# A change to a kernel

A Trainium2 kernel in raw Bass. Each change is traced through the code before it is run; then its result is given, and at the end why.

## The inputs

From the reference program:

~~~python
D_MODEL = 1024
BATCH = 1
SEQ = 256
DEPTH = 2
MIX_W = D_MODEL // 4
N_BRANCH = 4
CHUNK = 64
EPS = 1e-6
ROPE_BASE = 10000.0
CONV_K = 4
RET_HEADS = 4
RET_DK = MIX_W // RET_HEADS
RET_DV = MIX_W // RET_HEADS
SSD_HEADS = 4
SSD_P = MIX_W // SSD_HEADS
SSD_N = 128
SSD_GROUPS = 2
SSD_CONV_CH = MIX_W + 2 * SSD_GROUPS * SSD_N
GLA_HEADS = 4
GLA_DK = MIX_W // (2 * GLA_HEADS)
GLA_DV = MIX_W // GLA_HEADS
GLA_RANK = 16
GLA_TAU = 16.0
ML_HEADS = 4
ML_DK = MIX_W // ML_HEADS
ML_DV = MIX_W // ML_HEADS
D_FF = 2816
N_EXPERTS = 8
TOP_K = 2
EXPERT_FF = 2816
IN_SIZES = (
    MIX_W, MIX_W, MIX_W, MIX_W,
    MIX_W, SSD_CONV_CH, SSD_HEADS,
    GLA_HEADS * GLA_DK, GLA_HEADS * GLA_DK, MIX_W, MIX_W, GLA_RANK,
    2 * MIX_W, MIX_W, MIX_W, ML_HEADS, ML_HEADS,
    N_BRANCH * D_MODEL,
)
IN_COLS = sum(IN_SIZES)
Q_BLOCK = 128
NEG_INF = -1e30
MLA_HEADS = 8
QK_NOPE = 64
QK_ROPE = 32
V_HEAD = 64
Q_LORA = 256
KV_LORA = 128
ROPE_THETA = 10000.0
POOL_GROUPS = 4
def setup_inputs(seed=0):
    out = dict(first_inputs(seed))
    for name, value in second_inputs(seed + 1).items():
        if name != "x":
            out[name + "_2"] = value
    return out
def setup_inputs(seed=0):
    import zlib
    import numpy as np
    out = dict(_drawn_inputs(seed))
    spreads = {}
    factors = {'ret_norm_g': 4.864,
     'gla_norm_g': 2.789,
     'ml_conv_b': 3.07,
     'ml_b_i': 64.0,
     'ml_norm_g': 8.0,
     'g_cq_2': 5.71,
     'g_ckv_2': 3.471}
    for name, (base, spread) in spreads.items():
        noise = np.random.default_rng([zlib.crc32(name.encode()), seed]).standard_normal(out[name].shape)
        drawn = base * np.exp(spread * noise) if base else spread * noise
        out[name] = jnp.asarray(drawn.astype(out[name].dtype))
    for name, factor in factors.items():
        out[name] = (out[name] * factor).astype(out[name].dtype)
    return out
~~~

## The kernel

This version passes the check below. Parts that the changes do not touch are left out, as marked.

~~~python
import math
import numpy as np
from contextlib import ExitStack
import concourse.bass as bass
from concourse import mybir
F32 = mybir.dt.float32
F32R = mybir.dt.float32r
I32 = mybir.dt.int32
U32 = mybir.dt.uint32
ALU = mybir.AluOpType
ACT = mybir.ActivationFunctionType
AX = mybir.AxisListType
P = 128
STEP, LINE = 8, 16
T = 2
S = T * P
D = 1024
KD = D // P
EPS = 1e-6
HEAD_ROWS = 4
ROOT_SCALE = (1024.0 / 27.0) ** 2
ROOT_SEED = float(0x5F3759DF - 2 ** 31)
NH = 4
# ... lines 24 to 70 left out
    half = 32
# ... lines 72 to 196 left out
        self.index = {j: n for n, j in enumerate(jobs)}
# ... lines 198 to 203 left out
def build(nc, a, out):
# ... lines 205 to 210 left out
    with ctx:
        def in_lines(stack, name, shape, dt):
            tensor = stack.enter_context(nc.sbuf_tensor(name, shape, dt))
            if -(-math.prod(shape[1:]) // STEP) * STEP % LINE:
                stack.enter_context(nc.sbuf_tensor(name + "_rest", [P, STEP], F32))
            return tensor
        def sb(name, shape, dt=F32):
            return in_lines(ctx, name, shape, dt)
        def sem(name):
            return ctx.enter_context(nc.semaphore(name))
        ring = sb("ring", [P, 2, SLOTW])
        x = sb("x", [P, T, D])
        with ExitStack() as xn_memory:
            xn = xn_memory.enter_context(nc.sbuf_tensor("xn", [P, T, D], F32))
# ... lines 225 to 229 left out
        with ExitStack() as expert_rows:
            expert_rows.enter_context(nc.sbuf_tensor("pre_gain", [P, D], F32))
            ys_hi = expert_rows.enter_context(nc.sbuf_tensor("ys_hi", [P, D], F32R))
        merged = sb("merged", [P, T, D])
        gates = sb("gates", [P, 2, T, D])
# ... lines 235 to 238 left out
        gain = sb("gain", [P, D])
# ... lines 240 to 243 left out
        small = sb("small", [P, 160])
# ... lines 245 to 249 left out
        bc = sb("bc", [P, 2, 148])
# ... lines 251 to 253 left out
        gT = sb("gT", [P, S])
        table = sb("table", [1, MAXPASS + 2], I32)
        quad_rows = nc.dram_tensor("quad_rows", (4, T, P), F32).ap()
        with ExitStack() as mixers_memory:
            def mix(name, shape, dt=F32):
                return in_lines(mixers_memory, name, shape, dt)
            u_ret = mix("u_ret", [P, T, 1024])
# ... lines 261 to 264 left out
            probs = mix("probs", [P, NH, 384])
# ... lines 266 to 300 left out
        ident, tri, ones, after = const("ident"), const("tri"), const("ones"), const("after")
# ... lines 302 to 317 left out
        ssq, rstd, ssq_half = small[:, 0:2], small[:, 2:4], small[:, 136:140]
        ssq_gained, rstd_out, m_out, h_out, t_out = (small[:, 140 + 2 * n:142 + 2 * n] for n in range(5))
        hs, hr = small[:, 4:12], small[:, 12:20]
        dA = small[:, 20:28]
        e_tok, nb_tok = small[:, 28:36], small[:, 36:44]
# ... lines 323 to 331 stand in the diff
        eq, at_, tmp16 = (g1[:, 128 + 16 * n:144 + 16 * n].rearrange("p (t e) -> p t e", t=T) for n in range(3))
# ... lines 333 to 356 left out
        conv_b, conv_c, conv_x, convT = ch_in[:, 0:2], ch_in[:, 2:4], ch_in[:, 4:6], conv[:, 0:2]
# ... lines 358 to 376 left out
        pb = [ctx.enter_context(nc.psum_tensor(f"pb{n}", [P, 512], F32)) for n in range(4)]
        mb_all = ctx.enter_context(nc.psum_tensor("mb", [P, 4, 512], F32))
        mb = [mb_all[:, n] for n in range(4)]
# ... lines 380 to 384 left out
        squares, xn_ready = sem("squares"), sem("xn_ready")
        cq_in, first_hi, first_lo = sem("cq_in"), sem("first_hi"), sem("first_lo")
        ffn_x, down_read, tile_norm, hT_turned, second_turned = (sem(s) for s in (
            "ffn_x", "down_read", "tile_norm", "hT_turned", "second_turned"))
        half_ready, half_turned, tile_down = sem("half_ready"), sem("half_turned"), sem("tile_down")
        half_squares, narrow_in = sem("half_squares"), sem("narrow_in")
# ... lines 391 to 397 stand in the diff
        cums_mm, g_ready, e_ready, xs_mm, xdt_ready = (sem(s) for s in ("cums_mm", "g_ready", "e_ready", "xs_mm", "xdt_ready"))
# ... lines 399 to 429 left out
        pooled_mm, pooled_ready, poolT_mm, poolT_ready, convT_ready = (sem(s) for s in (
# ... lines 431 to 437 left out
        for L in range(2):
            BK.append(Banks(bank_jobs1(), *base, 0))
            base = BK[-1].end
        for L in range(2):
# ... lines 442 to 444 left out
        MIX, FFN = [0] * 4, [0] * 3
        for L in range(4):
# ... lines 447 to 526 left out
        for L in range(2):
# ... lines 528 to 636 left out
        def _(sp):
# ... lines 638 to 640 left out
            for item in items:
# ... lines 642 to 662 left out
                if item[0] == "up":
                    l = item[1]
                    sp.wait_ge(xn_ready, T * (6 + 4 * l))
# ... lines 666 to 679 left out
            for i in range(T):
                sp.wait_ge(xn_ready, T * LAST_NORM + i + 1)
# ... lines 682 to 684 left out
        def _(pool):
            def low_parts(lo, hi):
                for m in range(lo, hi):
                    pool.wait_ge(w_hi_ready, m + 1)
                    for half in range(2):
                        cols = slice(half * PIECE // 2, (half + 1) * PIECE // 2)
# ... lines 691 to 698 stand in the diff
            for L in range(2):
                o = HEAD_ROWS + 50 * L
# ... lines 701 to 716 left out
            def load_gain(n, src):
                place, landed, _, former = GAINS[n]
                if n == 6:
                    pool.wait_ge(x_ready, 3 * T)
                elif former is not None:
                    pool.wait_ge(xn_ready, T * (former + 1))
                pool.dma_start(place, src.partition_broadcast(P)).then_inc(landed, 16)
# ... lines 724 to 729 stand in the diff
                for n, name in enumerate(("ret_norm_g", "ssd_norm_g", "gla_norm_g", "ml_norm_g")):
                    pool.dma_start(ygain[:, n * MW:(n + 1) * MW], a[name][L].partition_broadcast(P)).then_inc(ygain_in, 16)
# ... lines 732 to 741 left out
            pool.wait_ge(xn_ready, T * 4)
# ... lines 743 to 750 left out
            for l in range(2):
# ... lines 752 to 754 left out
                pool.wait_ge(xn_ready, T * (n + 1))
# ... lines 756 to 769 left out
                for lo, hi in ((16, 24), (26, 30), (32, 40), (42, 50)):
                    low_parts(MIX[L] + lo, MIX[L] + hi)
# ... lines 772 to 777 stand in the diff
            mm, turn = nc.tensor.matmul, nc.tensor.transpose
            def weights(key):
# ... lines 780 to 969 left out
            def mixers(L):
# ... lines 971 to 992 left out
                for h in range(NH):
# ... lines 994 to 999 left out
                    mm(m[:, S:S + P], ident, const("negmask"), start=False, stop=True).then_inc(seg_mm, 1)
# ... lines 1001 to 1173 left out
            def experts():
# ... lines 1175 to 1181 left out
                mm(mb[3][:, 0:NE], ones, both[:, 1], start=False, stop=True).then_inc(ranks_mm, 1)
# ... lines 1183 to 1241 left out
                mm(mb[2][:, 0:1], ident, scratch[:, 0:1], start=True, stop=True).then_inc(moe_mm, 1)
# ... lines 1243 to 1245 left out
            def x_turn(l, i, half):
                n = 5 + 4 * l
                if i == 0:
                    bank = open_bank(BK[2 + l], ("xturn", i, half))
# ... lines 1250 to 1256 stand in the diff
            def first_proj(l, i, bank, ks):
                lo, n, _ = CHUNKS2[0]
# ... lines 1259 to 1265 left out
            def tile_starts(l):
# ... lines 1267 to 1271 left out
                else:
                    pe.wait_ge(x_ready, 2 * T)
# ... lines 1274 to 1357 left out
            def mixers2(l):
                L = 2 + l
                B = BK[L]
# ... lines 1361 to 1368 stand in the diff
                for g in range(4):
# ... lines 1370 to 1378 left out
                for kk in range(2):
                    for i in range(T):
                        turn(mb[1][:, kk * S + i * P:kk * S + (i + 1) * P], lat[:, i, kk * P:(kk + 1) * P], ident)
                for i in range(T):
                    turn(mb[2][:, i * P:(i + 1) * P], lat[:, i, MW:MW + P], ident)
# ... lines 1384 to 1390 stand in the diff
                split_chunk2(L, 3)
                pe.wait_ge(pooled_ready, l + 1)
# ... lines 1393 to 1466 left out
            for L in range(2):
# ... lines 1468 to 1470 left out
                if L == 0:
                    pe.wait_ge(rows_in, ROWS_ALL)
                    turn(mb[0][:, 0:P], rows, ident).then_inc(rows_turned, 1)
# ... lines 1474 to 1526 left out
        def _(act):
            f = nc.scalar.activation
            def square_tile(i, ready):
                act.wait_ge(*ready)
                f(gates[:, 0, i, :], x[:, i, :], ACT.Square, accum_out=ssq[:, i:i + 1]).then_inc(squares, 1)
            def x_turned(L, i, half):
                if i:
                    act.wait_ge(second_turned, 2 * (L - 2) + half + 1)
                else:
                    act.wait_ge(filled, BK[L].filled(("xturn", i, half)))
                f(hT[:, 4 * half:4 * half + 4, i * P:(i + 1) * P], turn_bank(i, half).rearrange("p (k s) -> p k s", k=4),
                  ACT.Copy).then_inc(hT_turned, 1)
            def x_high(L, i, half):
                f(hT_hi[:, 4 * half:4 * half + 4, i * P:(i + 1) * P], turn_bank(i, half).rearrange("p (k s) -> p k s", k=4),
                  ACT.Copy).then_inc(hT_hi_ready, 1)
            def square_sums(n, ready):
                if n:
                    act.wait_ge(xn_ready, T * n)
                for i in range(T):
                    act.wait_ge(*ready(i))
# ... lines 1547 to 1553 stand in the diff
                for i in range(T):
                    for h in range(2):
                        bank_square(h, i, pb[2 * i + h], (tile_down, u + 1) if i == 0 else place_used(FFN[u] + ALL_PIECES - 1))
            def empty(B, job, *moves):
                act.wait_ge(filled, B.filled(job))
                for dst, src, fn, sc in moves:
                    ins = f(dst, src, fn, scale=sc)
                ins.then_inc(act_emptied, 1)
# ... lines 1562 to 1565 left out
            def turned_early(L, dst):
                B = BK[L]
                for k in range(2):
                    bank = pb[B.index[("turn", 8 + k)] % 4]
                    act.wait_ge(half_turned, 2 * L + k + 1)
                    f(dst[:, 2 * k:2 * k + 2, :].rearrange("p k s -> p (k s)"), bank[:], ACT.Copy).then_inc(act_emptied, 1)
# ... lines 1572 to 1610 left out
            def high_parts(lo, hi):
                for m in range(lo, hi):
# ... lines 1613 to 1617 left out
                    f(w_hi[:, m % NPIECE], src, ACT.Copy).then_inc(w_hi_ready, 1)
            made = [0]
            def high_to(m):
                high_parts(made[0], m)
                made[0] = m
            def hT_high(L, qs=range(4)):
# ... lines 1624 to 1632 stand in the diff
            def gate(L, b, h, tiles=range(T)):
                B = BK[L]
                if b >= 2:
# ... lines 1636 to 1643 stand in the diff
                empty(B, job, (yT[:, b % 2].rearrange("p k s -> p (k s)"), pb[B.index[job] % 4][:], ACT.Copy, 1.0))
            def mixers(L):
                M0, M = MIX[L], MIX[L] + HEAD_PIECES
# ... lines 1647 to 1660 left out
                if L == 0:
                    act.wait_ge(perch_ready, 3)
                    f(ea, bc[:, :, 4:8], ACT.Exp).then_inc(ea_ready, 1)
                act.wait_ge(sp_abs, L + 1)
                f(sp_tmp[1], sp_tmp[0], ACT.Exp, scale=-1.0).then_inc(sp_exp, 1)
# ... lines 1666 to 1680 left out
                f(gT[:], mb[0][:, 0:S], ACT.Copy, scale=-1.0 / 16.0).then_inc(g_ready, 1)
                high_to(M + 14)
                for h in range(NH):
# ... lines 1684 to 1686 left out
                    f(probs[:, h, :], mb[h][:, 0:384], ACT.Exp).then_inc(seg_exp, 1)
# ... lines 1688 to 1693 left out
                for h in range(NH):
                    act.wait_ge(ml_arg, 4 * L + h + 1)
                    f(probs[:, h, :], probs[:, h, :], ACT.Exp, scale=-1.0).then_inc(ml_exp, 1)
# ... lines 1697 to 1727 left out
            def ffn(u):
# ... lines 1729 to 1731 left out
                for c in range(NF + 1):
                    g = u * NF + c
                    if c:
                        high_to(F + min(pieces(c) + 3, ALL_PIECES))
                        act.wait_ge(ht_mm, g)
                        if c == NF:
                            for i in range(T):
# ... lines 1739 to 1742 left out
                                f(fhT_hi[:, :, it], mb[2][:].rearrange("p (k s) -> p k s", k=2)[:, :, it],
                                  ACT.Copy).then_inc(ht_hi if i else first_hi, 1)
                        else:
                            f(fhT_hi[:].rearrange("p k s -> p (k s)"), mb[2][:], ACT.Copy).then_inc(ht_hi, 1)
                    if c < NF:
# ... lines 1748 to 1750 left out
                        for i in range(T):
# ... lines 1752 to 1757 left out
                            f(fsg[:, i, :], chunk_sums(u, c, i)[:, 0:FC], ACT.Silu, scale=rstd[:, i:i + 1]).then_inc(silu_done, 1)
            def experts():
# ... lines 1760 to 1762 left out
                def rows_high(passed):
                    act.wait_ge(e_used, passed * ALL_PIECES + NPIECE)
                    act.wait_ge(selT_ready, passed + 1)
                    for h in range(2):
                        f(ys_hi[:, h * 512:(h + 1) * 512], mb[h][:], ACT.Copy, scale=slot_weight).then_inc(ys_hi_ready, 1)
                with act.Fori(0, n_pass) as t:
                    def high_parts(lo, hi):
                        for n in range(lo, hi):
# ... lines 1771 to 1774 left out
                            f(w_hi[:, n % NPIECE], expert_piece(c, q), ACT.Copy).then_inc(e_hi_ready, 1)
                    def gathered(half):
                        act.wait_ge(gather_mm, 2 * t + half + 1)
                        f(xg_hi[:, 4 * half:4 * half + 4], mb[2 + half][:].rearrange("p (k s) -> p k s", k=4), ACT.Copy).then_inc(xg_hi_ready, 1)
# ... lines 1779 to 1785 left out
                    for c in range(NF + 1):
                        if c:
# ... lines 1788 to 1790 left out
                            f(fhT_hi[:, :, 0:P], mb[3][:, 0:2 * P].rearrange("p (k s) -> p k s", k=2), ACT.Copy).then_inc(e_ht_hi, 1)
# ... lines 1792 to 1797 left out
            def evac2(L, c):
                B = BK[L]
                flat2 = lambda t_: t_.rearrange("p b s -> p (b s)")
                for j, spec in enumerate(CHUNKS2[c][2]):
                    job = ("proj", c, j)
                    bank = pb[B.index[job] % 4]
                    if spec[0] == "ch":
                        dst = {CB: conv_b, CC: conv_c, CX: conv_x}[spec[1][0][0]]
                        empty(B, job, (flat2(dst), bank[:], ACT.Copy, 1.0))
# ... lines 1807 to 1813 stand in the diff
                    for i, (lo, hi) in enumerate(((0, P), (P, 384))):
                        c = 2 * hh + i
                        f(probs[:, hh, lo:hi], mb[hh][:, lo:hi], ACT.Exp, bias=nmx[:, c:c + 1], scale=(NOPE + ROPE) ** -0.5,
                          accum_out=sums[:, c:c + 1]).then_inc(att_exp, 1)
            def y_high(dst, src):
                f(dst, src, ACT.Copy).then_inc(mT_hi_ready, 1)
            def turned_high(L, job, dst):
                act.wait_ge(filled, BK[L].filled(job))
                y_high(dst, pb[BK[L].index[job] % 4][:].rearrange("p (k s) -> p k s", k=2))
            def mixers2(l):
# ... lines 1824 to 1837 stand in the diff
                high_to(M + 12)
                act.wait_ge(latT_mm, l + 1)
                f(cqT.rearrange("p b s -> p (b s)"), mb[1][:], ACT.Copy)
# ... lines 1841 to 1843 left out
                f(kT[NOPE:NOPE + ROPE], mb[2][0:ROPE, S:2 * S].unsqueeze(1).to_broadcast([ROPE, AH, S]), ACT.Copy).then_inc(latT_ready, 1)
# ... lines 1845 to 1871 left out
                act.wait_ge(convT_ready, 2 * l + 1)
# ... lines 1873 to 1878 stand in the diff
                ins.then_inc(qrT_ready, 1)
# ... lines 1880 to 1894 left out
                for n in range(2):
# ... lines 1896 to 1902 stand in the diff
                square_sums(2 * L, lambda i: (x_in[i], 16) if L == 0 else (x_ready, i + 1))
                for q in range(4):
                    high_to(MIX[L] + (2, 2, 3, 4)[q])
# ... lines 1906 to 1918 left out
                else:
# ... lines 1920 to 1924 left out
                    act.wait_ge(xn_ready, T * 4)
# ... lines 1926 to 1954 stand in the diff
                bank_square(*out(0, 0))
# ... lines 1956 to 1967 left out
        def _(v):
            tt, ts, stt, cp = nc.vector.tensor_tensor, nc.vector.tensor_scalar, nc.vector.scalar_tensor_tensor, nc.vector.tensor_copy
            chain = [0]
            def link(ins):
                chain[0] += 1
                ins.then_inc(dve_step, 1)
                v.wait_ge(dve_step, chain[0])
            def acted(B, job):
                v.wait_ge(act_emptied, B.emptied(job)[1])
            def rsqrt(r, m, done=None):
                t = r_tmp[:, 0:m.shape[1]]
                link(ts(r.bitcast(I32), m.bitcast(I32), -0.5, ROOT_SEED, ALU.mult, ALU.add))
                link(tt(t, r, r, ALU.mult))
                link(tt(t, t, m, ALU.mult))
                link(stt(out=t, in0=t, scalar=-10.0 / 3.0, in1=t, op0=ALU.add, op1=ALU.mult))
                link(stt(out=r, in0=t, scalar=5.0, in1=r, op0=ALU.add, op1=ALU.mult))
                link(tt(t, r, r, ALU.mult))
                link(tt(t, t, m, ALU.mult))
                ins = stt(out=r, in0=t, scalar=-64.0 / 3.0, in1=r, op0=ALU.add, op1=ALU.mult)
                if done is None:
                    link(ins)
# ... lines 1989 to 1998 stand in the diff
                link(stt(out=t, in0=r, scalar=r, in1=m, op0=ALU.mult, op1=ALU.mult))
                link(stt(out=t, in0=t, scalar=-10.0 / 3.0, in1=t, op0=ALU.add, op1=ALU.mult))
                link(stt(out=r, in0=t, scalar=5.0, in1=r, op0=ALU.add, op1=ALU.mult))
                link(stt(out=t, in0=r, scalar=r, in1=m, op0=ALU.mult, op1=ALU.mult))
                link(stt(out=r, in0=t, scalar=-64.0 / 3.0, in1=r, op0=ALU.add, op1=ALU.mult))
            def gains_landed(n):
                place, landed, count, _ = GAINS[n]
# ... lines 2006 to 2014 stand in the diff
                        op1=ALU.mult).then_inc(xn_ready, 1)
# ... lines 2016 to 2027 left out
            def softplus(L):
# ... lines 2029 to 2035 left out
                stt(out=sp_tmp[0], in0=X, scalar=-1.0, in1=X, op0=ALU.mult, op1=ALU.max).then_inc(sp_abs, 1)
            def softplus_end(L, part):
# ... lines 2038 to 2049 left out
                else:
# ... lines 2051 to 2054 left out
                    stt(out=X, in0=q, scalar=2.0, in1=X, op0=ALU.mult, op1=ALU.add).then_inc(soft_ready, 1)
# ... lines 2056 to 2117 left out
            def gla_factors(L, half):
# ... lines 2119 to 2125 left out
                tt(conv[:, 4 * half:4 * half + 4], gla_e, ch_in[:, 10:11].to_broadcast([P, 4, S]), ALU.mult).then_inc(gla_kq, 1)
            def gla_put_levels(L, rnd):
# ... lines 2128 to 2130 left out
                else:
                    dst = probs[:].rearrange("p h (a i) -> p h a i", i=P)[:, :, 0:3:2, :]
# ... lines 2133 to 2140 left out
            def mixers(L):
# ... lines 2142 to 2151 left out
                if L == 0:
# ... lines 2153 to 2156 left out
                    cp(bc[:, :, 20:148], mb[1][:, 0:2 * P].rearrange("p (l n) -> p l n", l=2)).then_inc(perch_ready, 1)
                    cp(bc[:, :, 0:20], mb[1][:, 2 * P:2 * P + 40].rearrange("p (l n) -> p l n", l=2)).then_inc(perch_ready, 1)
# ... lines 2159 to 2238 left out
                for h in range(NH):
# ... lines 2240 to 2243 left out
                    ts(probs[:, h, S:384], mb[h][:, S:384], e_tok[:, 4 + h:5 + h], 0.0, ALU.subtract, ALU.max).then_inc(ml_arg, 1)
# ... lines 2245 to 2318 left out
            def row_factors(n, u):
                v.wait_ge(squares, T * (n + 1))
                link(ts(r_in, ssq, ROOT_SCALE / D, ROOT_SCALE * EPS, ALU.mult, ALU.add))
                rsqrt(rstd, r_in, (rstd_ready, u + 1))
            def post_mixers(n, L):
                B = BK[L]
                g, g_next = gains_landed(n), gains_landed(n + 1)
                cols = [slice(h * 512, (h + 1) * 512) for h in range(2)]
# ... lines 2327 to 2337 stand in the diff
                            link(stt(out=merged[:, i, cols[1]], in0=bank(1, i), scalar=r, in1=g[:, cols[1]], op0=ALU.mult, op1=ALU.mult))
                            ins = tt(xv, xv, merged[:, i, cols[1]], ALU.add)
# ... lines 2340 to 2346 left out
                        tt(merged[:, i, cols[h]], xv, g_next[:, cols[h]], ALU.mult).then_inc(half_ready, 1)
                    v.wait_ge(half_ready, 4 * L + 2 * i + 2)
                    ts(t_out[:, i:i + 1], rstd_out[:, i:i + 1], 1.0, None, ALU.mult).then_inc(xn_ready, 1)
                v.wait_ge(xn_ready, T * (n + 1))
                ts(t_out, rstd_out, 1.0, None, ALU.mult).then_inc(xn_ready, T)
            def post_ffn(n, u):
                g = gains_landed(n)
                def gained(i):
                    for h in range(2):
                        cs = slice(h * 512, (h + 1) * 512)
                        if h:
# ... lines 2358 to 2364 stand in the diff
                            v.wait_ge(down_read, 2 * u + h - 1)
# ... lines 2366 to 2380 stand in the diff
                    else:
# ... lines 2382 to 2403 stand in the diff
                    xv = x[:, i, h * 512:(h + 1) * 512]
                    ins = tt(xv, xv, pb[2 * i + h][:], ALU.add)
                    if h == 0:
# ... lines 2407 to 2436 stand in the diff
                for i in range(T):
                    stt(out=x[:, i, :], in0=x[:, i, :], scalar=rstd[:, i:i + 1], in1=g, op0=ALU.mult,
                        op1=ALU.mult).then_inc(x_ready, 1)
                v.wait_ge(x_ready, 3 * T)
            def x_low(L, i, half):
                v.wait_ge(second_turned, 2 * (L - 2) + 2)
                v.wait_ge(hT_hi_ready, 4 * L + 2 * i + half + 1)
                ins = low(hT_lo_tile(i, half), turn_bank(i, half).rearrange("p (q a s) -> p q a s", q=2, a=2),
                          hT_hi[:, 4 * half:4 * half + 4, i * P:(i + 1) * P].rearrange("p (q a) s -> p q a s", a=2))
                if i:
                    ins.then_inc(hT_mix_split, 2)
                else:
                    ins.then_inc(dve_emptied, 1)
# ... lines 2450 to 2452 left out
            def turned_low(L, n, job, parts):
                y_low(L, n, parts, pb[BK[L].index[job] % 4][:].rearrange("p (k s) -> p k s", k=2)).then_inc(dve_emptied, 1)
# ... lines 2455 to 2479 left out
            def att_maxima(l, g):
                for hh in range(4):
# ... lines 2482 to 2487 left out
                    ts(nmx[:, 2 * hh:2 * hh + 2], mx[:, 2 * hh:2 * hh + 2], -(NOPE + ROPE) ** -0.5, None, ALU.mult).then_inc(att_max, 1)
# ... lines 2489 to 2494 left out
            def take_att(l, g):
                v.wait_ge(av_mm, 2 * l + g + 1)
                r3 = rsum.rearrange("p (h t) -> p t h", t=T)
                for i in range(T):
                    ins = tt(y_att[:, i, g * MW:(g + 1) * MW].rearrange("p (h w) -> p h w", h=4),
                             mb[i][:, 0:MW].rearrange("p (h w) -> p h w", h=4), r3[:, i].unsqueeze(2).to_broadcast([P, 4, VH]), ALU.mult)
                ins.then_inc(y_att_ready, 1)
            def mixers2(l):
# ... lines 2503 to 2508 stand in the diff
                for i in range(T):
# ... lines 2510 to 2531 left out
                rsqrt(lat_r[:, 0:2], lat_m[:, 0:2])
                normed(sgu_v, 2, slice(0, MW), MW + P, None, lat_r[:, 0:2], MW).then_inc(vn_ready, 1)
                v.wait_ge(sgu_turned, l + 1)
# ... lines 2535 to 2544 stand in the diff
                    link(ts(convT[:, b], conv_c[:, b], w(2), None, ALU.mult))
                    for s_ in (1, 2):
                        link(stt(out=convT[:, b, s_:S], in0=conv_c[:, b, 0:S - s_], scalar=w(2 - s_), in1=convT[:, b, s_:S],
                                 op0=ALU.mult, op1=ALU.add))
                tt(convT, convT, conv_b, ALU.mult).then_inc(convT_ready, 1)
# ... lines 2550 to 2585 left out
            def add_out(L, h):
                B = BK[L]
                cs = slice(h * 512, (h + 1) * 512)
                for i in range(T):
                    job = ("wout", h, i)
                    v.wait_ge(filled, B.filled(job))
                    tt(x[:, i, cs], x[:, i, cs], pb[B.index[job] % 4][:], ALU.add).then_inc(dve_emptied, 1)
                v.wait_ge(dve_emptied, B.emptied(("wout", h, 1))[1])
                g = gains_landed(2 * L + 1)
                for i in range(T):
                    tt(merged[:, i, cs], x[:, i, cs], g[:, cs], ALU.mult).then_inc(half_ready, 1)
# ... lines 2597 to 2665 left out
            def add_banks(ready):
                for i in range(T):
# ... lines 2668 to 2673 left out
                    ins.then_inc(x_ready, 1)
# ... lines 2675 to 2727 left out
            def experts():
# ... lines 2729 to 2739 left out
                with v.Fori(0, n_pass) as t:
# ... lines 2741 to 2762 left out
                    def places_back(c):
# ... lines 2764 to 2773 left out
                        else:
                            ts(selT[:], slot_rows, 0.0, None, ALU.is_gt).then_inc(selT_ready, 1)
                            v.wait_ge(selT_ready, t + 2)
                            step(ts(slot_no, slot_no, float(P), None, ALU.add))
                    for c in range(NF + 1):
# ... lines 2779 to 2788 left out
                        if c == 0:
                            v.wait_ge(sel_ready, t + 1)
                            qv = place.rearrange("p q t -> p (q t)")
                            step(ts(qv, qv, -float(P), None, ALU.add))
                        if c == 1 or c == 2:
                            select_places(step, (c - 1,))
# ... lines 2795 to 2802 stand in the diff
                norm(2 * L)
                mixers(L)
                low_range(MIX[L] + HEAD_PIECES + 42, MIX[L] + HEAD_PIECES + 48)
                add_out(L, 0)
                if L == 0:
# ... lines 2808 to 2812 left out
                    ts(t_out, rstd, 1.0, None, ALU.mult).then_inc(xn_ready, T)
                    ffn(0)
                else:
                    add_out(1, 1)
                    v.wait_ge(squares, T * 4)
                    link(ts(r_in, ssq, ROOT_SCALE / D, ROOT_SCALE * EPS, ALU.mult, ALU.add))
                    rsqrt(rstd, r_in)
                    for i in range(T):
                        ts(xn[:, i, :], merged[:, i, :], rstd[:, i:i + 1], None, ALU.mult).then_inc(xn_ready, 1)
# ... lines 2822 to 2848 left out
~~~

## The check

Each version is built for the chip and then run in the instruction-level simulator with its race detector on. The run must end, and the outputs must be finite and agree with the reference within bounds. A version can fail by a data race, a semaphore race, a deadlock, NaN or inf, wrong values, a read of memory that it has not written, or a refusal by the build. The simulator fills memory that was never written with NaN and refuses most reads of bytes that still belong to an earlier tile.

## Change 1, to the kernel above

~~~diff
--- before.py
+++ after.py
@@ -323,9 +323,6 @@
         em, den, rden = small[:, 44:52], small[:, 52:60], small[:, 60:68]
         negm = small[:, 68:76]
         r_tmp, r_in = small[:, 76:84], small[:, 84:86]
-        row_r = small[:, 86:88]
-        row_diag = probs[:, 0, 0:S].rearrange("p (t s) -> p t s", t=T)
-        row_once, row_twice = gT[:], bc[:].rearrange("p l n -> p (l n)")[:, 0:S]
         g0 = gates[:, 0].rearrange("p t d -> p (t d)")
         router = g1[:, 0:64].rearrange("p (k e) -> p k e", k=KD)
         logit, one1, one2, both = (g1[:, 64 + 16 * n:80 + 16 * n].rearrange("p (t e) -> p t e", t=T) for n in range(4))
@@ -391,7 +388,7 @@
         rows_turned, perch_ready, ea_ready = sem("rows_turned"), sem("perch_ready"), sem("ea_ready")
         x_ready = sem("x_ready")
         ident_in, tables_in, first_gain_in, rstd_ready = sem("ident_in"), sem("tables_in"), sem("first_gain_in"), sem("rstd_ready")
-        row_ready = sem("row_ready")
+        root_ready = sem("root_ready")
         pre_gain_in, ffn_gain_in = sem("pre_gain_in"), [sem(f"ffn_gain_in{k}") for k in range(2)]
         conv_raw, conv_ready = sem("conv_raw"), sem("conv_ready")
         alpha_mm, sp_abs, sp_exp, soft_ready = sem("alpha_mm"), sem("sp_abs"), sem("sp_exp"), sem("soft_ready")
@@ -691,8 +688,22 @@
                         ins = nc.gpsimd.tensor_tensor(w_lo[:, m % NPIECE, cols], source[m][0][:, cols],
                                                       w_hi[:, m % NPIECE, cols].bitcast(F32), ALU.subtract)
                     ins.then_inc(pool_split, 1)
+            roots = [0]
+            def root(dst, m, mean):
+                mean(nc.gpsimd.tensor_scalar).then_inc(root_ready, 1)
+                pool.wait_ge(root_ready, roots[0] + 1)
+                nc.gpsimd.tensor_tensor(dst, m, small[:, 159:160].to_broadcast(list(m.shape)), ALU.pow).then_inc(root_ready, 1)
+                roots[0] += 2
+            def norm_root(n):
+                pool.wait_ge(squares, T * (n + 1))
+                root(rstd, r_in, lambda ts: ts(r_in, ssq, 1.0 / D, EPS, ALU.mult, ALU.add))
+            def bank_root(n, i):
+                pool.wait_ge(squares, T * n + i + 1)
+                r, m = rstd_out[:, i:i + 1], m_out[:, i:i + 1]
+                root(r, m, lambda ts: ts(m, ssq_half[:, 2 + i:3 + i], ssq_half[:, i:i + 1], EPS, ALU.add, ALU.add))
             pool.memset(rows, 0.0).then_inc(ea_ready, 1)
             pool.wait_ge(ea_ready, 1)
+            norm_root(0)
             first_slot, landed = find[(0, "proj", 0)]
             pool.wait_ge(arrived[first_slot], landed)
             pool.dma_start(cst[:, P:], cdram[:, P:]).then_inc(tables_in, 16)
@@ -724,6 +735,7 @@
             for L in range(2):
                 if L:
                     load_gain(2 * L, a["mix_norm_g"][L])
+                    norm_root(2 * L)
                     pool.wait_ge(y_ready, 4 * L)
                 else:
                     pool.wait_ge(filled, BK[0].filled(("proj", 3, 0)))
@@ -772,6 +784,9 @@
                 pool.wait_ge(merged_ready, L + 1)
                 load_gain(n + 2, a["g_pre_ffn_2"][l])
                 load_gain(n + 3, a["g_post_ffn_2"][l])
+                for m in (n + 1, n + 3):
+                    for i in range(T):
+                        bank_root(m, i)
         ROWS_ALL = 16 * (8 + 6 + 6)
         @block.tensor
         def _(pe):
@@ -1250,7 +1265,7 @@
                     pe.wait_ge(tile_norm, l + 1)
                 else:
                     bank = mb[half]
-                    pe.wait_ge(xn_ready, T * (n + l))
+                    pe.wait_ge(xn_ready, T * (n + 1))
                 for kk in range(4):
                     ins = turn(bank[:, kk * P:(kk + 1) * P], xn[:, i, (4 * half + kk) * P:(4 * half + kk + 1) * P], ident)
                 ins.then_inc(second_turned if i else filled, 1)
@@ -1361,8 +1376,6 @@
                 tile_starts(l)
                 pe.wait_ge(hT_mix_split, 4 * L + 4)
                 split_jobs(L, ("proj", 1), range(4))
-                pe.wait_ge(row_ready, 2 * l + 2)
-                mm(mb[3][:, 0:S], ones, probs[:, 0, 0:S], start=True, stop=True)
                 if l == 0:
                     pe.wait_ge(cst2_in, 16)
                 acted(B, ("proj", 1, 1))
@@ -1384,7 +1397,6 @@
                     ins = turn(mb[2][0:ROPE, S + i * P:S + (i + 1) * P], k_rot[:, i], ident)
                 ins.then_inc(latT_mm, 1)
                 pe.wait_ge(sgu_in, 16 * (l + 1))
-                pe.wait_ge(pooled_ready, l + 1)
                 for g in range(4):
                     ins = turn(mb[3][:, g * P:(g + 1) * P], sgu_w[:, g], ident)
                 ins.then_inc(sgu_turned, 1)
@@ -1547,7 +1559,8 @@
                     f(gates[:, 0, i, :], x[:, i, :], ACT.Square, accum_out=ssq[:, i:i + 1]).then_inc(squares, 1)
             def bank_square(h, i, bank, ready):
                 act.wait_ge(*ready)
-                ins = f(gates[:, 0, i, h * 512:(h + 1) * 512], bank[:], ACT.Square, accum_out=ssq_half[:, 2 * h + i:2 * h + i + 1])
+                ins = f(gates[:, 0, i, h * 512:(h + 1) * 512], bank[:], ACT.Square, scale=1.0 / 32,
+                        accum_out=ssq_half[:, 2 * h + i:2 * h + i + 1])
                 ins.then_inc(squares if h else half_squares, 1)
             def down_squares(n, u):
                 act.wait_ge(xn_ready, T * n)
@@ -1624,9 +1637,9 @@
                 for q in qs:
                     act.wait_ge(act_emptied, BK[L].emptied(("turn", q))[1])
                     f(hT_hi[:, 2 * q:2 * q + 2], hT[:, 2 * q:2 * q + 2], ACT.Copy).then_inc(hT_hi_ready, 1)
-            def merged_turned(L):
+            def merged_turned(L, qs=range(4)):
                 B = BK[L]
-                for q in range(4):
+                for q in qs:
                     job = ("turn", 4 + q)
                     act.wait_ge(filled, B.filled(job))
                     f(hT_hi[:, 2 * q:2 * q + 2].rearrange("p k s -> p (k s)"), pb[B.index[job] % 4][:], ACT.Copy).then_inc(mT_hi_ready, 1)
@@ -1636,8 +1649,7 @@
                     act.wait_ge(dve_emptied, B.emptied(("merge", b - 2, 1, 1))[1])
                 for i in tiles:
                     job = ("gate", b, h, i)
-                    empty(B, job, (gates[:, b % 2, i, h * 512:(h + 1) * 512], pb[B.index[job] % 4][:], ACT.Sigmoid,
-                                   row_r[:, i:i + 1] if L >= 2 else 1.0))
+                    empty(B, job, (gates[:, b % 2, i, h * 512:(h + 1) * 512], pb[B.index[job] % 4][:], ACT.Sigmoid, 1.0))
             def yturned(L, b):
                 job = ("yturn", b)
                 B = BK[L]
@@ -1807,7 +1819,7 @@
                     else:
                         i, col, w = spec[1:]
                         dst = {CQ: u_ret[:, i, 0:416], PI: u_ret[:, i, 512:1024], SV: sgu_v[:, i]}[col]
-                        empty(B, job, (dst, bank[:, 0:w], ACT.Copy, row_r[:, i:i + 1]))
+                        empty(B, job, (dst, bank[:, 0:w], ACT.Copy, 1.0))
             def att_exps(l, g):
                 for hh in range(4):
                     act.wait_ge(att_max, 4 * (2 * l + g) + hh + 1)
@@ -1824,14 +1836,11 @@
                 L = 2 + l
                 B = BK[L]
                 M = MIX[L]
-                act.wait_ge(row_ready, 2 * l + 1)
                 evac2(L, 0)
                 high_to(M + 6)
                 evac2(L, 1)
                 high_to(M + 8)
                 act.wait_ge(pooled_mm, l + 1)
-                f(row_once, mb[3][:, 0:S], ACT.Copy)
-                f(row_twice, mb[3][:, 0:S], ACT.Square)
                 f(pooled[:].rearrange("p t n -> p (t n)"), mb[0][:], ACT.Copy).then_inc(pooled_ready, 1)
                 high_to(M + 10)
                 evac2(L, 2)
@@ -1873,6 +1882,7 @@
                 y_high(conv_parts[0][0], convT)
                 high_to(M + 26)
                 gate(L, 1, 0)
+                high_to(M + 28)
                 act.wait_ge(qrT_mm, l + 1)
                 for hh in range(4):
                     ins = f(qT[NOPE:NOPE + ROPE, hh:AH:4], mb[0][32 * hh:32 * hh + 32, :].rearrange("p (g s) -> p g s", g=2), ACT.Copy)
@@ -1896,7 +1906,7 @@
                     turned_high(L, ("yturn", 3, n), att_parts[n][0])
                 high_to(M + 52)
                 gate(L, 3, 1)
-                high_to(M + 58)
+                high_to(M + 57)
             act.dma_start(cst[:, 0:P], cdram[:, 0:P]).then_inc(ident_in, 16)
             act.dma_start(gain[:], a["mix_norm_g"][0].partition_broadcast(P)).then_inc(first_gain_in, 16)
             for L in range(2):
@@ -1926,29 +1936,34 @@
             for l in range(2):
                 L, n = 2 + l, 5 + 4 * l
                 def square_gained(i):
-                    act.wait_ge(xn_ready, T * 5 + i + 1)
-                    f(u_ret[:, i, :], u_ret[:, i, :], ACT.Square, accum_out=ssq_gained[:, i:i + 1]).then_inc(squares, 1)
-                if l == 0:
+                    act.wait_ge(xn_ready, T * 4 + i + 1)
+                    f(gates[:, 1, i, :], xn[:, i, :], ACT.Square, accum_out=ssq_gained[:, i:i + 1]).then_inc(squares, 1)
+                if l:
+                    square_tile(0, (ffn_x, 1))
+                    high_to(MIX[L] + 4)
+                    x_turned(L, 0, 0)
+                    x_turned(L, 0, 1)
+                    square_tile(1, (ffn_x, 2))
+                    x_high(L, 0, 0)
+                    x_high(L, 0, 1)
+                else:
+                    square_tile(0, (x_ready, T + 1))
+                    square_gained(0)
+                    square_tile(1, (x_ready, T + 2))
                     high_to(MIX[L] + 2)
-                square_tile(0, (ffn_x, 1) if l else (x_ready, T + 1))
-                if l:
-                    high_to(MIX[L] + 3)
-                x_turned(L, 0, 0)
-                x_turned(L, 0, 1)
-                x_high(L, 0, 0)
-                x_high(L, 0, 1)
-                if l:
+                    x_turned(L, 0, 0)
+                    x_turned(L, 0, 1)
+                    square_gained(1)
+                    x_high(L, 0, 0)
+                    x_high(L, 0, 1)
                     high_to(MIX[L] + 4)
-                square_tile(1, (ffn_x, 2) if l else (x_ready, T + 2))
                 for half in range(2):
                     x_turned(L, 1, half)
                     x_high(L, 1, half)
-                if l == 0:
-                    square_gained(0)
-                    square_gained(1)
-                    high_to(MIX[L] + 4)
                 mixers2(l)
-                merged_turned(L)
+                merged_turned(L, (0, 1))
+                high_to(MIX[L] + 58)
+                merged_turned(L, (2, 3))
                 high_to(MIX[L] + 62)
                 out = lambda h, i: (h, i, pb[BK[L].index[("wout", h, i)] % 4], (filled, BK[L].filled(("wout", h, i))))
                 act.wait_ge(xn_ready, T * (n + 1))
@@ -1989,10 +2004,8 @@
                 else:
                     ins.then_inc(done[0], 1)
                     v.wait_ge(*done)
-            def factor(i):
-                m = m_out[:, i:i + 1]
-                link(ts(m, ssq_half[:, 2 + i:3 + i], ssq_half[:, i:i + 1], ROOT_SCALE / D, ALU.add, ALU.mult))
-                tile_root(i)
+            def factor(k):
+                v.wait_ge(root_ready, 4 + 2 * (k + 1))
             def tile_root(i):
                 r, t, m = (col[:, i:i + 1] for col in (rstd_out, t_out, m_out))
                 link(ts(r.bitcast(I32), m.bitcast(I32), -0.5, ROOT_SEED, ALU.mult, ALU.add))
@@ -2006,9 +2019,7 @@
                 v.wait_ge(landed, count)
                 return place
             def norm(n, dst=xn):
-                v.wait_ge(squares, T * (n + 1))
-                link(ts(r_in, ssq, ROOT_SCALE / D, ROOT_SCALE * EPS, ALU.mult, ALU.add))
-                rsqrt(rstd, r_in)
+                v.wait_ge(root_ready, n + 2)
                 g = gains_landed(n)
                 for i in range(T):
                     stt(out=dst[:, i, :], in0=x[:, i, :], scalar=rstd[:, i:i + 1], in1=g, op0=ALU.mult,
@@ -2327,11 +2338,9 @@
                 bank = lambda h, i: pb[B.index[("wout", h, i)] % 4][:]
                 for i in range(T):
                     v.wait_ge(half_squares, n - 6 + i + 1)
-                    link(ts(ssq_half[:, i:i + 1], ssq_half[:, i:i + 1], D * EPS, None, ALU.add))
                     link(tt(merged[:, i, cols[0]], bank(0, i), g[:, cols[0]], ALU.mult))
                 for i in range(T):
-                    v.wait_ge(squares, T * n + i + 1)
-                    factor(i)
+                    factor(4 * (L - 2) + i)
                     for h in range(2):
                         xv, r = x[:, i, cols[h]], rstd_out[:, i:i + 1]
                         if h:
@@ -2358,7 +2367,6 @@
                             v.wait_ge(squares, T * n + i + 1)
                         else:
                             v.wait_ge(half_squares, n - 6 + i + 1)
-                            link(ts(ssq_half[:, i:i + 1], ssq_half[:, i:i + 1], D * EPS, None, ALU.add))
                         ins = tt(merged[:, i, cs], pb[2 * i + h][:], g[:, cs], ALU.mult)
                         if i:
                             ins.then_inc(down_read, 1)
@@ -2366,15 +2374,19 @@
                         else:
                             link(ins)
                 def add_x(i):
-                    factor(i)
+                    factor(4 * (u - 1) + 2 + i)
                     ins = stt(out=x[:, i], in0=merged[:, i], scalar=rstd_out[:, i:i + 1], in1=x[:, i], op0=ALU.mult, op1=ALU.add)
                     if u == 2:
                         ins.then_inc(xn_ready, 1)
                     else:
                         ins.then_inc(ffn_x, 1)
                         v.wait_ge(ffn_x, i + 1)
-                def next_rows(i):
-                    ins = tt(xn[:, i, :], x[:, i, :], gains_landed(n + 1), ALU.mult)
+                def next_norm(i):
+                    v.wait_ge(squares, T * (n + 1) + i + 1)
+                    link(ts(m_out[:, i:i + 1], ssq[:, i:i + 1], ROOT_SCALE / D, ROOT_SCALE * EPS, ALU.mult, ALU.add))
+                    tile_root(i)
+                    g_next = gains_landed(n + 1)
+                    ins = stt(out=xn[:, i, :], in0=x[:, i, :], scalar=rstd_out[:, i:i + 1], in1=g_next, op0=ALU.mult, op1=ALU.mult)
                     if i:
                         v.wait_ge(tile_norm, 2)
                         ins.then_inc(xn_ready, 2 * T)
@@ -2382,22 +2394,12 @@
                         ins.then_inc(tile_norm, 1)
                 gained(0)
                 add_x(0)
+                gained(1)
                 if u == 1:
-                    next_rows(0)
-                gained(1)
+                    next_norm(0)
                 add_x(1)
                 if u == 1:
-                    next_rows(1)
-                    for i in range(T):
-                        for half in range(2):
-                            x_low(3, i, half)
-                    v.wait_ge(squares, T * (n + 2))
-                    link(ts(m_out, ssq, ROOT_SCALE / D, ROOT_SCALE * EPS, ALU.mult, ALU.add))
-                    row_root(1)
-            def row_root(l):
-                rsqrt(row_r, m_out, (row_ready, 2 * l + 1))
-                tt(row_diag, ident.unsqueeze(1).to_broadcast([P, T, P]), row_r.unsqueeze(2).to_broadcast([P, T, P]),
-                   ALU.mult).then_inc(row_ready, 1)
+                    next_norm(1)
             def add_tile(i, ready):
                 v.wait_ge(*ready)
                 for h in range(2):
@@ -2407,30 +2409,31 @@
                         link(ins)
                 ins.then_inc(x_ready, 1)
             def final_and_first(scattered):
-                g, both_gains = gains_landed(4), merged[:, 0]
-                def first_rows(i):
+                g, g_next = gains_landed(4), gains_landed(5)
+                def gained(i):
                     v.wait_ge(moe_mm, 1)
                     v.wait_ge(x_ready, T + i + 1)
-                    ins = tt(xn[:, i, :], x[:, i, :], both_gains, ALU.mult)
+                    tt(xn[:, i, :], x[:, i, :], g, ALU.mult).then_inc(xn_ready, 1)
+                def first_norm(i):
+                    v.wait_ge(xn_ready, 4 * T + i + 1)
+                    v.wait_ge(squares, 4 * T + 2 * i + 2)
+                    r, m = r_in[:, i:i + 1], m_out[:, i:i + 1]
+                    link(ts(r, ssq[:, i:i + 1], ROOT_SCALE / D, ROOT_SCALE * EPS, ALU.mult, ALU.add))
+                    link(ts(m, r, EPS, None, ALU.mult))
+                    link(stt(out=m, in0=ssq_gained[:, i:i + 1], scalar=ROOT_SCALE / D, in1=m, op0=ALU.mult, op1=ALU.add))
+                    tile_root(i)
+                    ins = stt(out=xn[:, i, :], in0=xn[:, i, :], scalar=rstd_out[:, i:i + 1], in1=g_next, op0=ALU.mult, op1=ALU.mult)
                     if i:
                         v.wait_ge(tile_norm, 1)
                         ins.then_inc(xn_ready, T)
                     else:
                         ins.then_inc(tile_norm, 1)
                 add_tile(0, scattered(0))
-                first_rows(0)
+                gained(0)
                 add_tile(1, scattered(1))
-                first_rows(1)
-                for i in range(T):
-                    tt(u_ret[:, i, :], x[:, i, :], g, ALU.mult).then_inc(xn_ready, 1)
-                for i in range(T):
-                    for half in range(2):
-                        x_low(2, i, half)
-                v.wait_ge(squares, 4 * T + 2 * T)
-                link(ts(r_in, ssq, ROOT_SCALE / D, ROOT_SCALE * EPS, ALU.mult, ALU.add))
-                link(ts(m_out, r_in, EPS, None, ALU.mult))
-                link(stt(out=m_out, in0=ssq_gained, scalar=ROOT_SCALE / D, in1=m_out, op0=ALU.mult, op1=ALU.add))
-                row_root(0)
+                first_norm(0)
+                gained(1)
+                first_norm(1)
             def final_x():
                 g = gains_landed(4)
                 rsqrt(rstd, r_in)
@@ -2503,6 +2506,9 @@
                 L = 2 + l
                 B = BK[L]
                 M = MIX[L]
+                for i in range(T):
+                    for half in range(2):
+                        x_low(L, i, half)
                 acted(B, ("proj", 0, 1))
                 if l == 0:
                     v.wait_ge(cst2_in, 16)
@@ -2535,10 +2541,7 @@
                 link(cp(scratch[:], mb[3][:]))
                 nc.vector.memset(sgu_wT[BLOCKED:P, :, 0:BLOCKED], 0.0).then_inc(sgu_wT_ready, 1)
                 acted(B, ("proj", 3, 1))
-                v.wait_ge(pooled_ready, l + 1)
                 link(tt(conv_c, conv_c, conv_x, ALU.mult))
-                link(tt(conv_c, conv_c, row_twice.unsqueeze(1).to_broadcast([P, 2, S]), ALU.mult))
-                tt(conv_b, conv_b, row_once.unsqueeze(1).to_broadcast([P, 2, S]), ALU.mult)
                 for b in range(2):
                     o = HEAD_ROWS + 100 + 12 * l
                     w = lambda k: perch[:, o + 2 * k + b:o + 2 * k + b + 1]
@@ -2795,8 +2798,6 @@
                         if 4 <= c <= 8:
                             places_back(c)
                 assert n[0] == STEPS, n[0]
-                gains_landed(4)
-                tt(merged[:, 0], gains_landed(5), gain[:], ALU.mult)
                 rows_low(n_pass)
                 final_and_first(lambda i: (scatter_mm, n_pass * T + (1 + i)))
             for L in range(2):
~~~

### Trace

1. The hunks in order.
 - Aliases `row_r` (`small[:, 86:88]`), `row_diag`, `row_once` and `row_twice` go.
 - Semaphore `row_ready` becomes `root_ready`.
 - Pool gains `root`, `norm_root` and `bank_root`, which write `r_in`, `rstd`, `m_out` and `rstd_out` and read `small[:, 159:160]`. They are called at the start, at L=1, and four times per `l`.
 - PE: the i=1 turn waits `T * (n + 1)`; the `row_diag` matmul into `mb[3]` and one `pooled_ready` wait go.
 - ACT: bank squares take scale 1/32; gate and projection scales become 1.0; tile-start order and `high_to` points move; `square_gained` reads `xn` and writes `gates[:, 1]`.
 - DVE: `factor` and `norm` wait on `root_ready`; `next_norm`, `gained` and `first_norm` are new; `x_low` moves into `mixers2`; the row multiplies and the combined gain go.

2. `root_ready` counts. Each `root` adds 2. `norm_root(0)` gives 2, and `norm(0)` waits `n + 2` = 2. `norm_root(2)` gives 4, and `norm(2)` waits 4. After that, `factor(k)` waits `4 + 2 * (k + 1)`. The k values are 0,1 (`post_mixers`, L=2), 2,3 (`add_x`, u=1), 4,5 (L=3) and 6,7 (u=2), so the waits run 6 to 20. Pool issues m = 6,6,8,8,10,10,12,12 in that order. The counts match.

3. `squares` counts. Eight arrive through norm 3. The l=0 start gives tile 0 = 9, gained 0 = 10, tile 1 = 11, gained 1 = 12. `first_norm(i)` waits `4 * T + 2 * i + 2` = 10 and 12. `bank_root(6, i)` waits 13 and 14; two for norm 7 reach 16; `bank_root(8, i)` waits 17 and 18; `next_norm(i)` waits `T * 9 + i + 1` = 19 and 20. These agree.

4. `xn_ready`. It stands at 8, `gained` makes 9 and 10, and `first_norm(1)` adds 2 for 12 = `T * 6`. ACT waits `T * 4 + i + 1` = 9 and 10. PE's `T * (n + 1)` is 12 for n=5. `post_mixers` then gives 14 and 16, `next_norm(1)` adds 4, and PE waits 20 for n=9. The count is closed by `ins.then_inc(xn_ready, 2 * T)`.

5. Is there a cycle at the l=0 start? DVE: `add_tile(0)`, `gained(0)`, `add_tile(1)`, `first_norm(0)`, `gained(1)`, `first_norm(1)`. ACT: tile 0, gained 0, tile 1, then the turns of tile 0, then gained 1. The turns need `tile_norm` 1, which needs only `squares` 10. No cycle. The in-place write of `xn[:, i]` against ACT's read is held by `v.wait_ge(squares, 4 * T + 2 * i + 2)`.

6. l=1: `next_norm(0)` follows `gained(1)`, which needs `squares` 18 from the last bank square; ACT then does `square_tile(0, (ffn_x, 1))` for 19. `ffn_x` 1 came from `add_x(0)`, so this progresses. The effect of `high_to(MIX[L] + 4)` before the turns depends on the left-out `high_parts` waits.

7. Pool's read of `ssq_half[:, i]`: `bank_root` waits only `squares`, raised by the h=1 square. The h=0 square precedes it on ACT, whose queue is strict FIFO according to the Trainium skill's PSUM page. The `squares` increment is attached to the later h=1 square and fires at its completion, so the wait covers the h=0 square too. The overwrite side is closed for the down squares: `act.wait_ge(xn_ready, T * n)` in `down_squares` follows DVE's `factor`, which followed pool's completed root.

8. Could pool's new waits block DVE? `bank_root(n + 1, i)` stands behind `load_gain(n + 3, ...)`. If gain 8 reused gain 6's place, the load would wait for `post_mixers(6)`, which needs that root. Two `ffn_gain_in` semaphores and the `merged_ready` wait suggest separate places, but the GAINS table is left out. Undecided.

9. Mean values. Square with scale 1/32 gives x²/1024, so the half sums add to the mean. `ts(m, ..., EPS, ALU.add, ALU.add)` adds EPS once. Removal of `D * EPS` on DVE matches. In `norm_root`, `1.0 / D` and EPS are right for a true power root. `first_norm` keeps ROOT_SCALE with `tile_root`, as that polynomial expects.

10. Removed waits. `mb[3]` was held for ACT's two row copies; both are gone, so the turn of `sgu_w` needs no `pooled_ready` for them. The DVE `pooled_ready` wait guarded `row_once` and `row_twice`, also gone. `acted(B, ("proj", 3, 1))` remains for `conv_c`. Closed.

11. `square_gained` writes `gates[:, 1, i, :]`, the region apparently named `g1`, home of routing values. ACT gets there after `xn_ready` 9, when DVE has passed `moe_mm` and the first scatter. Whether the second scatter reads `g1` is left out.

12. The new operand of `root`: `small[:, 159:160].to_broadcast(...)` with `ALU.pow`. The exponent must be -0.5. Who writes it? The named slices printed end at `142 + 2 * 4` = 150. No hunk adds a memset, and no printed line writes column 159. The Trainium skill does not say whether GpSimd accepts pow.

13. Could an unseen writer come first? Inside pool's block, `low_parts`, the new defs and `pool.memset(rows, 0.0)` precede `norm_root(0)`; none touches `small`. Pool then waits only `ea_ready` 1, which it raises itself, and `squares` 2, which ACT raises. ACT's printed start issues two DMAs and goes to `square_sums`. A DVE write would have no wait on pool's side. Only a statement in the left-out lines before the block could supply the value in order, and the previous version shows no use for it.

14. Consequence on the printed lines: the first `root` reads column 159 as unwritten NaN, `rstd` becomes NaN, and `norm(0)` would carry it into `xn`.

15. Weighing. The semaphore ledger is consistent throughout. The outstanding fault is the exponent column, met first on every schedule unless a left-out line before the block fills it. Next come the gain-place cycle and the `gates[:, 1]` reuse, both undecided. The forecast is a read of never-written memory at pool's first root, with considerable uncertainty from the left-out setup.

Verdict before the run: it reads memory that it has not written, or goes out of bounds (chance of passing: 43 in 100).

### Result

The version read memory that it had not written, or went out of bounds.

~~~text
RuntimeError: Attempt to read data for sbuf tensor small (id: 27) accessed memory that's uninitialized
~~~

## Trying a fix

Steps 12 to 14 of the trace found this fault. The message names tensor `small`, id 27; its printed line gives no column. The unwritten operand is `small[:, 159:160]`, the exponent that `root` reads. It needs -0.5 before `norm_root(0)`, and one write on Pool serves every root.

~~~diff
--- before.py
+++ after.py
@@ -702,4 +702,5 @@
                 r, m = rstd_out[:, i:i + 1], m_out[:, i:i + 1]
                 root(r, m, lambda ts: ts(m, ssq_half[:, 2 + i:3 + i], ssq_half[:, i:i + 1], EPS, ALU.add, ALU.add))
+            pool.memset(small[:, 159:160], -0.5)
             pool.memset(rows, 0.0).then_inc(ea_ready, 1)
             pool.wait_ge(ea_ready, 1)
~~~

The exponent is written ahead of the `rows` memset, whose `ea_ready` increment Pool awaits before the first root; `low_parts` likewise signals two Pool instructions through the last one. No semaphore count moves and no space is added. The risks are a left-out use of column 159, and faults the first one hid: the gain load ahead of `bank_root` or the reuse of `gates[:, 1]`. A pass is more likely than not. Chance of passing: 72 in 100.

The patched version passed the check.

The run confirms that the missing exponent was the only fault the check could find, though not on a chip, where the patched version was not run. The memset cures the fault: every root on Pool now reads a written -0.5. No semaphore count moves and no part of the change is given up. None of the risks the forecast named showed in the check: a left-out use of column 159, the gain load and the reuse of `gates[:, 1]`.

## Why change 1 failed

The check decides the case: this read of memory that was never written is refused. Before the change the roots ran on DVE, whose `rsqrt` and `tile_root` take their constants as immediates such as `ROOT_SEED`, so no column had to be filled. A chip would be harmed too (not run): the exponent would be whatever the column held, so `rstd` and every later root on Pool would be wrong unless that happened to be -0.5.

The trace in hindsight. The forecast before the first run was right. Steps 12 and 13 decided it: no printed writer of column 159, no outside order before the first root. Both rested partly on left-out lines.

False: step 5, "needs only `squares` 10": `first_norm(0)` also waits `xn_ready` 9 and stands after `add_tile(1, scattered(1))`. Step 13, "waits only": before the pow, Pool also waits `root_ready` 1, raised by its own `tensor_scalar`. Step 14, "`rstd` becomes NaN": the simulator refused the read itself.

The doubts of step 7 (`ssq_half`), step 8 (a cycle over gain places) and step 11 (`gates[:, 1]`) rested on left-out lines or on queue order. The patched version keeps that code, so the check found no fault there; the chip was not run. `ALU.pow` on Pool was accepted by build and simulator.

To carry over. When a change makes an instruction take a constant from a slice of a scratch tensor, find what writes the needed value to every element of that slice that is read, and see that it is ordered before the first read.
